# A change to a kernel

A Trainium2 kernel in raw Bass. Each change is traced through the code before it is run; then its result is given, and at the end why.

## The inputs

From the reference program:

~~~python
D_MODEL = 1024
BATCH = 1
SEQ = 512
DEPTH = 1
DEC_BATCH = 8
DEC_SEQ = 1
PAST_LEN = 4096
PAGE_SIZE = 128
N_META = 16
MIX_WIDTH = D_MODEL
SSM_WIDTH = MIX_WIDTH // 2
CONV_WIDTH = MIX_WIDTH - SSM_WIDTH
SSM_GROUP_CH = 16
SSM_GROUPS = SSM_WIDTH // SSM_GROUP_CH
SSM_STATE = 64
CONV_HEADS = 8
CONV_HEAD_DIM = CONV_WIDTH // CONV_HEADS
CONV_K = 3
N_EXPERTS = 32
TOP_K = 4
D_FF = D_MODEL
SWIGLU_LIMIT = 7.0
SWIGLU_ALPHA = 1.702
MOE_BLOCK = 128
EPS = 1e-5
DT_MIN = 1e-3
DT_MAX = 1e-1
kernel_name = "hymba_s5_shortconv_moe_step"
~~~

The reference program's inputs, by name, type and shape:

~~~text
x_prompt: float32 [1, 512, 1024]
x_sample: float32 [8, 1, 1024]
state_ssm_re: float32 [1, 8, 32, 64]
state_ssm_im: float32 [1, 8, 32, 64]
state_conv: float32 [1, 8, 2, 512]
meta_tokens: float32 [16, 1024]
norm_mix: float32 [1, 1024]
w_in: float32 [1, 1024, 2048]
ssm_a_re: float32 [1, 32, 64]
ssm_a_im: float32 [1, 32, 64]
ssm_log_dt: float32 [1, 32]
ssm_b_re: float32 [1, 32, 64, 16]
ssm_b_im: float32 [1, 32, 64, 16]
ssm_c_re: float32 [1, 32, 16, 64]
ssm_c_im: float32 [1, 32, 16, 64]
ssm_d: float32 [1, 512]
w_glu: float32 [1, 512, 512]
b_glu: float32 [1, 512]
conv_w: float32 [1, 3, 512]
norm_out_ssm: float32 [1, 512]
norm_out_conv: float32 [1, 512]
w_out: float32 [1, 1024, 1024]
norm_ffn: float32 [1, 1024]
w_router: float32 [1, 1024, 32]
b_router: float32 [1, 32]
w_gate_up: float32 [1, 32, 1024, 2048]
b_gate_up: float32 [1, 32, 2048]
w_down: float32 [1, 32, 1024, 1024]
b_down: float32 [1, 32, 1024]
norm_final: float32 [1024]
~~~

## The kernel

This version passes the check below. Parts that the changes do not touch are left out, as marked.

~~~python
import math
from contextlib import ExitStack
import concourse.bass as bass
from concourse import mybir
F32 = mybir.dt.float32
F32R = mybir.dt.float32r
BF16 = mybir.dt.bfloat16
I32 = mybir.dt.int32
U32 = mybir.dt.uint32
ALU = mybir.AluOpType
ACT = mybir.ActivationFunctionType
AX_X = mybir.AxisListType.X
P = 128
D = 1024
KD = D // P
NMETA, SEQ, NDEC = 16, 512, 8
NPROMPT = NMETA + SEQ
TOK = NPROMPT + NDEC
NT = (TOK + P - 1) // P
LAST = TOK - (NT - 1) * P
W = 512
MT = W // P
# ... lines 23 to 31 left out
FF = D
EPS = 1e-5
# ... lines 34 to 38 left out
PAIRS = (3, 3, 3, 3)
FIRST_EXTRA = 2 + 2 * PAIRS[0]
TOP = FIRST_EXTRA + 2 + 2 * PAIRS[1]
SECOND_EXTRA = TOP + 1 + 2 * PAIRS[2]
FINAL = SECOND_EXTRA + 2 + 2 * PAIRS[3]
NPOS = FINAL + 1
SMALL_RANK = sum(PAIRS) + 5
QUARTER_RANK = E - 2
RUNS = (2, FIRST_EXTRA + 1, TOP + 1, SECOND_EXTRA + 1)
SMALLS = (0, PAIRS[0], PAIRS[0] + PAIRS[1] + 1, PAIRS[0] + PAIRS[1] + PAIRS[2] + 1)
WIDES = (2, PAIRS[0] + 3, PAIRS[0] + PAIRS[1] + 4, PAIRS[0] + PAIRS[1] + PAIRS[2] + 5)
# ... lines 50 to 56 stand in the diff
SWEEP = [(k, half) for k in range(4) for half in range(2)] + [(k, half) for half in range(2) for k in range(4, 8)]
LOADS = 8
SLOTS = 6
MISS = 4096.0
PC_NF = 36
# ... lines 62 to 64 left out
def rows(i):
    return P if i < NT - 1 else LAST
def refine_rsqrt(nc, done, r, t, v):
    done(nc.vector.reciprocal(r, r))
    done(nc.vector.tensor_tensor(t, r, r, ALU.mult))
    done(nc.vector.tensor_tensor(t, t, v, ALU.mult))
    done(nc.vector.tensor_scalar(t, t, -0.5, 1.5, ALU.mult, ALU.add))
    return nc.vector.tensor_tensor(r, r, t, ALU.mult)
def hybrid_step(nc, a, out):
    scratch = {
        "u": nc.dram_tensor("u_shuffle", [W, CH, YC], F32).ap(),
        "hf": nc.dram_tensor("ffn_in", [TOK, D], F32).ap(),
        "acc": nc.dram_tensor("token_sums", [TOK, D], F32).ap(),
        "bias": nc.dram_tensor("bias_rows", [E, 4, 3, 512], BF16).ap(),
    }
    with ExitStack() as ctx:
# ... lines 81 to 84 left out
        bank = [ctx.enter_context(nc.psum_tensor(f"bank{i}", [P, 512], F32)) for i in range(8)]
        keep = {
            "x": sb(ctx, "x", [P, NT, D]),
# ... lines 88 to 93 left out
        with ExitStack() as st:
            mid = {
                "ymix": sb(st, "ymix", [P, MT, TOK]),
                "cmix": sb(st, "cmix", [P, MT, TOK]),
                "w_out": sb(st, "w_out", [P, KD, D]),
# ... lines 99 to 101 left out
            with ExitStack() as s2:
# ... lines 103 to 105 left out
                landed = keep["landed"]
                experts(nc, a, out, scratch, s2, sb, sem, bank, keep, mid, tables, landed)
def mixer(nc, a, out, scratch, stack, sb, sem, bank, keep, mid):
# ... lines 109 to 112 left out
    flat = keep["ring_lo"][:, :, :].rearrange("p a b -> p (a b)")
    BLK = KD * W
    w_in = flat.rearrange("p (blk k n) -> p blk k n", blk=4, k=KD)
    toep = flat[:, 0:CH * W].rearrange("p (t n) -> p t n", t=CH)
    ZN = GP * NCH
    wb = flat[:, BLK:BLK + 2 * GP * P].rearrange("p (r g n) -> p r g n", r=2, g=GP)
# ... lines 119 to 202 left out
    def _(sp):
# ... lines 204 to 247 left out
        for b in range(2):
            if b == 0:
                sp.wait_ge(s["y_psum"], 8)
# ... lines 251 to 257 left out
    def _(act):
# ... lines 259 to 265 left out
        def root(c):
            lo, hi = FIRST[c]
            act.wait_ge(s["var"], c + 1)
            nc.scalar.activation(ss[:, NT + lo:NT + hi], ss[:, lo:hi], ACT.Sqrt).then_inc(s["root"], 1)
        def scale(i):
            n = rows(i)
            act.wait_ge(s["rstd"], 1 + sum(i >= hi for lo, hi in FIRST))
            nc.scalar.activation(xs[i][0:n], x[0:n, i, :], ACT.Copy, scale=ss[0:n, NT + i:NT + i + 1]).then_inc(s["xs"], 1)
# ... lines 274 to 290 left out
        nc.scalar.activation(sm[:, 1, :], par[:, 2, :], ACT.Exp, scale=float(CH)).then_inc(s["exps"], 1)
        act.wait_ge(s["cleared"], 1)
        for n, m in enumerate(ORDER):
# ... lines 294 to 297 left out
            if m < MT:
# ... lines 299 to 301 left out
                nc.scalar.activation(u_ch[:, m, 0, DEC0:YC], b1[:, NPROMPT - HALF:REST], ACT.Copy).then_inc(proj_free[n % 2], 1)
            else:
                dst = zg[:, m - 4, 2:2 + TOK]
                nc.scalar.activation(dst[:, 0:HALF], b0[:, 0:HALF], ACT.Copy)
                nc.scalar.activation(dst[:, HALF:TOK], b1[:, 0:REST], ACT.Copy).then_inc(proj_free[n % 2], 1)
        act.wait_ge(s["c_psum"], 1)
        act.wait_ge(s["k_psum"], 1)
        nc.scalar.activation(kT, bank[6][:], ACT.Copy).then_inc(s["k_sb"], 1)
        for j in range(8):
            if j == 2:
                act.wait_ge(s["k_psum"], 2)
                nc.scalar.activation(tkern, bank[6][:], ACT.Copy).then_inc(s["k_sb"], 1)
            act.wait_ge(s["pt_psum"], j + 1)
            r, q = j // 4, j % 4
            nc.scalar.activation(wb[:, r, 4 * q:4 * q + 4, :], bank[PT_BANK[j % 3]][:].rearrange("p (g n) -> p g n", g=4), ACT.Copy).then_inc(s["wb"], 1)
        for j in range(8):
            act.wait_ge(s["v_psum"], j + 1)
            nc.scalar.activation(v_sb[:, :, 2 * j:2 * j + 2, :],
                                 bank[4 + j % 2][:, 0:4 * UC].rearrange("p (g r c) -> p r g c", g=2, r=2), ACT.Copy).then_inc(s["v"], 1)
# ... lines 321 to 324 left out
        def y_out(j):
            g0 = j % 2 + 8 * (j // 2)
            act.wait_ge(s["y_psum"], j + 1)
            nc.scalar.activation(y_blk[:, :, :].rearrange("c t (g h) -> c g t h", h=GCH)[:, g0:g0 + 7:2],
                                 bank[4 + j % 2][0:YC, :].rearrange("c (g t h) -> c g t h", g=4, t=CH), ACT.Copy).then_inc(s["y_blk"], 1)
        def take_channels(m):
            for h in range(2):
                act.wait_ge(s["yt_psum"], 2 * m + h + 1)
                c0 = (2 * m + h) * 4 * YC
                nc.scalar.activation(y_ch[:, c0:c0 + 4 * YC], bank[6 + h][:, 0:4 * YC], ACT.Copy).then_inc(s["y_ch"], 1)
        def gelu(m):
            act.wait_ge(s["gel_in"], m + 1)
            g_m = gel[:, m * CH * YC:(m + 1) * CH * YC]
            nc.scalar.activation(g_m, g_m, ACT.Sigmoid, scale=2 * math.sqrt(2 / math.pi)).then_inc(s["gel_sig"], 1)
# ... lines 339 to 374 left out
    def _(pool):
# ... lines 376 to 407 left out
    def _(pe):
# ... lines 409 to 533 left out
        def chunk_outputs(m):
# ... lines 535 to 547 left out
            last.then_inc(s["y_psum"], 2)
# ... lines 549 to 631 left out
    def _(dve):
        count = [0]
        def done(ins):
            count[0] += 1
            ins.then_inc(dve_step, 1)
            dve.wait_ge(dve_step, count[0])
# ... lines 638 to 662 left out
        def variance(c):
            lo, hi = FIRST[c]
            dve.wait_ge(s["ss"], hi)
            ts(ss[:, lo:hi], ss[:, lo:hi], 1.0 / D, ALU.mult, EPS, ALU.add).then_inc(s["var"], 1)
        def inverse(c):
            lo, hi = FIRST[c]
            dve.wait_ge(s["root"], c + 1)
            refine_rsqrt(nc, done, ss[:, NT + lo:NT + hi], ss[:, 2 * NT + lo:2 * NT + hi], ss[:, lo:hi]).then_inc(s["rstd"], 1)
# ... lines 671 to 696 left out
        mag, rho, kk, r, hh, h2, sn, vs, t0, t1, cs, er, ei, er2, ei2, nr, den, cr, ci = (sm[:, i, :] for i in range(19))
# ... lines 698 to 725 left out
        for _ in range(3):
# ... lines 727 to 865 left out
        def sq(m):
# ... lines 867 to 891 left out
        tt(sq(0), sq(0), sq(3), ALU.add).then_inc(s["csq"], 1)
# ... lines 893 to 908 left out
        tt(sq(0), sq(0), sq(MT - 1), ALU.add).then_inc(s["ysq"], 1)
# ... lines 910 to 912 left out
        "slotval": sb(stack, "slotval", [P, NT, E, 2, 3], BF16),
# ... lines 914 to 925 left out
        "quarter": sb(stack, "quarter", [P, 1]),
# ... lines 927 to 950 left out
def router(nc, a, scratch, stack, sb, sem, bank, keep, mid, tb):
# ... lines 952 to 954 left out
    ymix, cmix, w_out = mid["ymix"], mid["cmix"], mid["w_out"]
    xg, onehot = loop_views(mid)[0], loop_views(mid)[1]
    sq = buf("sq", [P, MT, TOK])
# ... lines 958 to 1005 left out
    before = buf("before", [E, 1])
# ... lines 1007 to 1016 left out
    keep["landed"] = [sem(f"landed{j}") for j in range(LOADS)]
    keep["loop"] = {n: sem("e_" + n) for n in "onehot idx x_in xT_psum x_hi x_lo w_hi w_lo sel_psum bias_used".split()}
    e = keep["loop"]
    keep["rest"] = {"onehot": (s["consts"], 1), "sel_psum": (s["first_psum"], 1), "sel": (s["mix_var"], 1), "row": (s["mix_root"], 1),
                    "idx": (s["wr"], 1), "x_in": (sem("rest_x_in"), 0), "xT": (s["count_psum"], 1), "x_s": (s["xg_clear"], 1),
# ... lines 1022 to 1024 left out
    TILES = [NT - 1] + list(range(NT - 1))
# ... lines 1026 to 1048 left out
    def _(sp):
        sp.dma_start(w_r[:], a["w_router"][0].rearrange("(k p) e -> p k e", p=P)).then_inc(s["wr_in"], 16)
        sp.dma_start(b_r[:], a["b_router"].to_broadcast([P, E])).then_inc(s["wr_in"], 16)
        sp.dma_start(gffn[:], a["norm_ffn"].to_broadcast([P, D])).then_inc(s["gffn_in"], 16)
        for c in range(P // E):
            sp.dma_start(bdn[c * E:(c + 1) * E, :], a["b_down"][0]).then_inc(bdn_in, 16)
        for j in range(4):
            weight_load(sp, a, keep, mid, 0, j).then_inc(keep["landed"][j], 16)
        for q, i in enumerate(TILES):
            if q == Q:
                sp.wait_ge(s["mm"], 4 * Q + 3)
                for j in (4, 5):
                    weight_load(sp, a, keep, mid, 0, j).then_inc(keep["landed"][j], 16)
            sp.wait_ge(s["x_new"], 2 * q + 2)
            sp.dma_start(scratch["acc"][i * P:i * P + rows(i), :], x[0:rows(i), i, :]).then_inc(acc_set, 16)
            sp.wait_ge(s["hf"], q + 1)
            sp.dma_start(scratch["hf"][i * P:i * P + rows(i), :], hf[0:rows(i), q % 2, :]).then_inc(hf_stored[q % 2], 16)
# ... lines 1066 to 1072 left out
        for j in range(6, LOADS):
            weight_load(sp, a, keep, mid, 0, j).then_inc(keep["landed"][j], 16)
    @block.gpsimd
    def _(pool):
        g = nc.gpsimd
        steps = [0]
        def done(ins):
            steps[0] += 1
            ins.then_inc(s["pool_step"], 1)
            pool.wait_ge(s["pool_step"], steps[0])
# ... lines 1083 to 1116 left out
    def _(act):
        count = [0]
        def near_rsqrt(out, half, v, signal):
# ... lines 1120 to 1122 left out
            nc.scalar.activation(out, half, ACT.Exp, scale=-0.5).then_inc(signal, 1)
        def take_xT(q):
# ... lines 1125 to 1128 left out
            for c in range(2):
                nc.scalar.activation(xT[:, q % 2, 4 * c:4 * c + 4, 0:n],
                                     bank[4 + c][:].rearrange("p (k t) -> p k t", k=4)[:, :, 0:n], ACT.Copy).then_inc(s["xT"], 1)
        def take_strips(q):
            n = rows(TILES[q])
            act.wait_ge(s["logits"], 2 * q + 1)
            nc.scalar.activation(lT[:, 0:n], bank[6][:, 0:n], ACT.Copy).then_inc(s["xT"], 1)
# ... lines 1136 to 1142 left out
        def root(q):
# ... lines 1144 to 1150 left out
        def spread(q):
            act.wait_ge(s["gates"], q + 1)
            nc.scalar.activation(gate4[:, q], gate[:, TILES[q], :].unsqueeze(1).to_broadcast([P, P // E, E]), ACT.Copy).then_inc(s["gate4"], 1)
        def take_bias(j):
            i, h = TILES[j // 2], j % 2
            act.wait_ge(s["bd_psum"], j + 1)
            nc.scalar.activation(x[0:rows(i), i, h * 512:(h + 1) * 512], bank[BD_BANK[j]][0:rows(i), :], ACT.Copy).then_inc(keep["bd_sb"], 1)
# ... lines 1158 to 1180 left out
        nc.scalar.activation(gT[:, 0:Q * P], bank[0][:], ACT.Copy).then_inc(s["gT"], 1)
# ... lines 1182 to 1191 left out
        nc.scalar.activation(gT[:, Q * P:NT * P], bank[3][:, 0:P], ACT.Copy).then_inc(s["gT"], 1)
        for j in range(5, 2 * Q):
            take_bias(j)
        act.wait_ge(keep["landed"][0], 16)
        nc.scalar.activation(tb["w_hi0"][:, 0, :].rearrange("p (u n) -> p u n", u=2), unit0, ACT.Copy).then_inc(e["w_hi"], 1)
        for j in range(2 * Q, 2 * NT):
            take_bias(j)
        for h in range(2):
            act.wait_ge(*((s["gT_psum"], 3), (e["xT_psum"], 1))[h])
            nc.scalar.activation(tb["x_hi"][:, 4 * h:4 * h + 4, :].rearrange("p k t -> p (k t)"), bank[XT_BANK[h]][:], ACT.Copy).then_inc(e["x_hi"], 1)
    @block.tensor
    def _(pe):
# ... lines 1204 to 1253 left out
        def ranks(q):
            pe.wait_ge(s["mask"], q + 1)
            nc.tensor.matmul(bank[7][:, q * E:(q + 1) * E], tri[:], mask_b[:, TILES[q], :], start=(q == 0), stop=True).then_inc(s["rank_psum"], 1)
# ... lines 1257 to 1298 left out
            last = nc.tensor.matmul(bank[6][:, 200:203], onehot[:, i, :], tb["slotval"][:, i, 0, 0, :], start=(i == 0), stop=(i == NT - 1))
# ... lines 1300 to 1315 left out
            last = nc.tensor.matmul(bank[6][:, 208:214], onehot[:, i, :], tb["slotval"][:, i, 0, :, :].rearrange("p b c -> p (b c)"),
                                    start=(i == 0), stop=(i == NT - 1))
# ... lines 1318 to 1330 left out
    def _(dve):
        v = nc.vector
        steps = [0]
        def done(ins):
            steps[0] += 1
            ins.then_inc(s["step"], 1)
            dve.wait_ge(s["step"], steps[0])
# ... lines 1338 to 1356 left out
        slotval = tb["slotval"]
# ... lines 1358 to 1371 left out
            v.tensor_scalar(tb["quarter"][:], tokv[:, 0:1], Q_SLOTS - 0.5, None, ALU.is_gt)
# ... lines 1373 to 1377 left out
                done(v.scalar_tensor_tensor(out=tb["quarter"][:], in0=tokv[:, 0:1], scalar=c * Q_SLOTS - 0.5, in1=tb["quarter"][:], op0=ALU.is_gt, op1=ALU.add))
# ... lines 1379 to 1391 left out
        def variance(q):
            i, n = TILES[q], rows(TILES[q])
            dve.wait_ge(s["xsq"], 2 * q + 2)
            v.tensor_scalar(row[0:n, 2, i:i + 1], row[0:n, 0, i:i + 1], row[0:n, 1, i:i + 1], EPS, ALU.add, ALU.add).then_inc(s["x_var"], 1)
# ... lines 1396 to 1524 left out
        slot_rows(TILES[Q], TILES[Q] + 1).then_inc(e["onehot"], 1)
# ... lines 1526 to 1530 left out
def experts(nc, a, out, scratch, stack, sb, sem, bank, keep, mid, tb, landed):
# ... lines 1532 to 1540 left out
    x_s = buf("x_s", [P, MT, P])
    h_s = buf("h_s", [P, MT, P])
# ... lines 1543 to 1552 left out
    rest_sel = keep["x"][:, 2, 768:770]
    rest_row = keep["x"][:, 2, 776:777]
    rest_idx = keep["x"][:, 2, 784:785].bitcast(I32)
    x_rest, y_rest, g_rest, u_rest = (keep["x"][:, 1, c * 256:(c + 1) * 256] for c in range(4))
# ... lines 1557 to 1559 left out
    ssf = keep["pcol"][:, 0:3 * NT].rearrange("p (a i) -> p a i", a=3)
    junk = keep["ring_lo"][:, 0:2, :]
    gfin = keep["x"][:, 0, :]
    TILES = keep["tiles"]
# ... lines 1564 to 1566 left out
    t0 = {n: v[1] for n, v in keep["spent"].items()}
# ... lines 1568 to 1575 left out
    r0 = {n: v[1] for n, v in keep["rest"].items()}
# ... lines 1577 to 1599 left out
    def over_expert(eng, b):
        return eng.value_load(tb["over_i"][0:1, 0, bass.ds(b, 1)], min_val=0, max_val=E - 1)
# ... lines 1602 to 1604 left out
    def _(sp):
# ... lines 1606 to 1613 left out
        def load_behind_wide(e, q, lq, small=False):
            (bias_rows_small if small else bias_rows)(e, q)
            for j in range(LOADS):
                sp.wait_ge(s["w_lo"], UNITS * lq + (4, 8, 14, 16, 18, 20, 22, 24)[j])
                weight_load(sp, a, keep, mid, e, j).then_inc(landed[j], 16)
        def load_behind_small(e, q, sq, small=False):
            (bias_rows_small if small else bias_rows)(e, q)
            for j in range(LOADS):
                sp.wait_ge(t["s_used"], t0["s_used"] + LOADS * sq + (j + 1))
                weight_load(sp, a, keep, mid, e, j).then_inc(landed[j], 16)
        def load_behind_rest(e, q, lq):
            bias_rows_small(e, q)
            for j in range(LOADS):
                sp.wait_ge(s["w_lo"], UNITS * lq + (4, 8, 14, 16, 18, 20, 22, 24)[j])
                if j % 4 < 3:
                    sp.wait_ge(r["used"], r0["used"] + 3 * (j // 4) + j % 4 + 1)
                else:
                    done = ("sums", "y_psum")[j // 4]
                    sp.wait_ge(r[done], r0[done] + 1)
                weight_load(sp, a, keep, mid, e, j).then_inc(landed[j], 16)
# ... lines 1634 to 1659 left out
        sp.dma_start(gfin, a["norm_final"].unsqueeze(0).to_broadcast([P, D])).then_inc(t["g_in"], 16)
        overflow(sp, lambda b: load_behind_small(over_expert(sp, b), b + NPOS, b + LAST_SMALL, True))
        sp.wait_ge(t["sums"], t0["sums"] + 1)
        for q, i in enumerate(TILES):
            sp.dma_start(total(q), scratch["acc"][i * P:i * P + rows(i)]).then_inc(x_in[i], 16)
# ... lines 1665 to 1677 left out
    def _(pool):
# ... lines 1679 to 1685 left out
        def scatter(q, side, parts=1):
            pool.wait_ge(s["y_sb"], q + 1)
# ... lines 1688 to 1694 left out
        def gather_rest():
            pool.wait_ge(r["idx"], r0["idx"] + 1)
# ... lines 1697 to 1700 left out
        def scatter_rest():
            pool.wait_ge(r["y_sb"], r0["y_sb"] + 1)
            pool.sem_inc(t["turns"], 1)
            nc.gpsimd.indirect_dma_start(row_parts["acc", 4], bass.IndirectOffsetOnAxis(ap=rest_idx[:, 0:1].bitcast(U32), axis=0),
                                         y_rest, None, bounds_check=4 * TOK - 1, oob_is_err=False,
                                         compute_op=ALU.add).then_inc(r["stored"], 16)
            pool.wait_ge(r["stored"], r0["stored"] + 16)
# ... lines 1708 to 1711 left out
        def add_bias(q):
            i = TILES[q]
            pool.wait_ge(keep["bd_sb"], 2 * (q + 1))
            pool.dma_start(scratch["acc"][i * P:i * P + rows(i), :], keep["x"][0:rows(i), i, :], accum_op=ALU.add).then_inc(keep["bd_added"], 16)
# ... lines 1716 to 1725 left out
        def pair(run, i, side, next_parts=2):
# ... lines 1727 to 1729 left out
            scatter(q, side, 2)
            gather(q + 2, next_parts)
            added(q)
            scatter(q + 1, 1 - side)
# ... lines 1734 to 1741 left out
        gather(TOP)
        gather_rest()
        added(TOP - 2)
        scatter(TOP - 1, 1, 2)
        gather(TOP + 1, 2)
        added(TOP - 1)
        scatter_rest()
        scatter(TOP, 0)
# ... lines 1750 to 1758 left out
        gather(FINAL, 4)
        added(FINAL - 2)
        scatter(FINAL - 1, 0, 4)
        added(FINAL - 1)
        gather(NPOS, 4)
        more = more_blocks(pool)
        scatter(FINAL, 1, 4)
# ... lines 1766 to 1771 stand in the diff
            if j >= 16 and j % 2 == 0:
                act.wait_ge(landed[j // 2 - 4], 16 * loads)
            elif j < 16 and SWEEP[j][1] == 0 and SWEEP[j][0] % 2 == 0:
                act.wait_ge(landed[SWEEP[j][0] // 2], 16 * loads)
            if not first:
                act.wait_ge(s["w_used"], UNITS * lq + (j + 1 - SLOTS))
            nc.scalar.activation(high(j), raw(j), ACT.Copy).then_inc(s["w_hi"], 1)
        def take_x(q):
            act.wait_ge(s["xT_psum"], q + 1)
            for h in range(2):
                nc.scalar.activation(x_hi[:, 4 * h:4 * h + 4, :].rearrange("p k t -> p (k t)"), bank[6 + h][:], ACT.Copy).then_inc(s["x_hi"], 1)
        def take_x_small(q):
            act.wait_ge(s["xT_psum"], q + 1)
            nc.scalar.activation(x_s[:, :, :].rearrange("p j t -> p (j t)"), bank[6][:], ACT.Copy).then_inc(t["x_s"], 1)
        def take_x_quarter(q):
            act.wait_ge(s["xT_psum"], q + 1)
            nc.scalar.activation(x_s[:, 0:2, :].rearrange("p j t -> p (j t)"), bank[6][:, 0:256], ACT.Copy).then_inc(t["x_s"], 1)
        def gated(q, lq, half):
            act.wait_ge(s["w_used"], UNITS * lq + (12, 16)[half])
# ... lines 1791 to 1793 left out
        def take_h(q, half):
            act.wait_ge(s["hT_psum"], 2 * q + half + 1)
            nc.scalar.activation(h_hi[:, 4 * half:4 * half + 4, :].rearrange("p k t -> p (k t)"), bank[6 + half][:], ACT.Copy).then_inc(s["h_hi"], 1)
        def take_y(q, side, banks, widths):
            act.wait_ge(s["y_out"], q + 1)
            act.wait_ge(s["curd"], q + 1)
            for h, (b, n) in enumerate(zip(banks, widths)):
                last = nc.scalar.activation(yo[:, h * 512:h * 512 + n], bank[b][:, 0:n], ACT.Copy, scale=gate_cur[:, side:side + 1])
            last.then_inc(s["y_sb"], 1)
            act.wait_ge(s["y_sb"], q + 1)
            act.sem_inc(s["y_free"], 1)
        def wide(q, side, lq, next_parts, loads):
            for j in range(SLOTS, UNITS):
                if j == 17:
                    gated(q, lq, 0)
                elif j == 20:
                    take_h(q, 0)
                elif j == 21:
                    gated(q, lq, 1)
                elif j == 23:
                    take_h(q, 1)
                split(loads, lq, j)
            if next_parts == 4:
                take_x_quarter(q + 1)
            elif next_parts == 2:
                take_x_small(q + 1)
            else:
                split(loads + 1, lq + 1, 0)
                take_x(q + 1)
                for j in range(1, SLOTS):
                    split(loads + 1, lq + 1, j)
            act.wait_ge(s["w_used"], UNITS * lq + UNITS)
            take_y(q, side, [4, 5], [512, 512])
        def rest_gated():
            act.wait_ge(r["sums"], r0["sums"] + 1)
            nc.scalar.activation(g_rest, bank[7][:, 0:256], ACT.Gelu_apprx_sigmoid).then_inc(r["sig"], 1)
# ... lines 1830 to 1857 stand in the diff
                else:
                    act.wait_ge(t["s_used"], t0["s_used"] + LOADS * sq + 4)
                c = slice(256 * half, 256 * half + 256)
                nc.scalar.activation(g_sb[:, c], bank[2 * half][:, 0:256], ACT.Gelu_apprx_sigmoid).then_inc(s["sig"], 1)
                act.wait_ge(s["hT_psum"], 2 * q + half + 1)
                nc.scalar.activation(h_s[:, 2 * half:2 * half + 2, :].rearrange("p j t -> p (j t)"), bank[5][:, c], ACT.Copy).then_inc(s["h_hi"], 1)
            split(loads + 1, lq, 0)
            split(loads + 1, lq, 1)
# ... lines 1866 to 1871 stand in the diff
            split(loads + 1, lq, 5)
        def quarter_hidden(q, sq, turned):
            act.wait_ge(t["s_used"], t0["s_used"] + LOADS * sq + 4)
            nc.scalar.activation(g_sb[:, 0:256], bank[0][:, 0:256], ACT.Gelu_apprx_sigmoid).then_inc(s["sig"], 2)
            act.wait_ge(s["hT_psum"], 2 * q + 2)
            nc.scalar.activation(h_s[:, 0:2, :].rearrange("p j t -> p (j t)"), turned[:, 0:256], ACT.Copy).then_inc(s["h_hi"], 2)
        def quarter(q, sq, side=0):
            quarter_hidden(q, sq, bank[5])
            act.wait_ge(t["s_used"], t0["s_used"] + LOADS * sq + LOADS)
            take_y(q, side, [4], [256])
            take_x_quarter(q + 1)
# ... lines 1883 to 1887 left out
        def pair(run, i, side, next_parts=2):
            q = RUNS[run] + 2 * i
            small(q, side, i + SMALLS[run], q + 1, i + WIDES[run])
            wide(q + 1, 1 - side, i + WIDES[run], next_parts, q + 2)
        with act.Fori(0, PAIRS[0] - 1) as i:
            pair(0, i, 0)
        pair(0, PAIRS[0] - 1, 0, 1)
# ... lines 1895 to 1902 stand in the diff
        pair(2, PAIRS[2] - 1, 1, 1)
        wide(SECOND_EXTRA, 1, WIDES[3] - 1, 2, SECOND_EXTRA + 1)
        with act.Fori(0, PAIRS[3] - 1) as i:
            pair(3, i, 0)
        pair(3, PAIRS[3] - 1, 0, 4)
        quarter(FINAL - 1, LAST_SMALL - 1)
        quarter(FINAL, LAST_SMALL, 1)
        overflow(act, lambda b: quarter(b + NPOS, b + (LAST_SMALL + 1)))
        def square(q):
            i, n = TILES[q], rows(TILES[q])
            act.wait_ge(x_in[i], 48 if i in (0, NT - 1) else 32)
            if q >= 2:
                act.wait_ge(t["sq"], t0["sq"] + q - 1)
            nc.scalar.activation(junk[0:n, q % 2], total(q), ACT.Square, accum_out=ssf[0:n, 2, i:i + 1]).then_inc(t["sq"], 1)
        nc.scalar.preload_act_table(ACT.Sqrt)
        square(0)
        for q, i in enumerate(TILES):
            n = rows(i)
            if 1 <= q < NT - 1:
                square(q + 1)
            act.wait_ge(t["var"], t0["var"] + q + 1)
            nc.scalar.activation(ssf[0:n, 0, i:i + 1], ssf[0:n, 2, i:i + 1], ACT.Sqrt).then_inc(t["root"], 1)
# ... lines 1925 to 1927 left out
    def _(pe):
        def select(e, q, b=7):
            pe.wait_ge(s["onehot"], q + 1)
            for i in range(NT):
                last = nc.tensor.matmul(bank[b][:, 0:6], onehot[:, i, :], tb["slotval"][:, i, bass.ds(e, 1), :, :].rearrange("p a b c -> p (a b c)"),
                                        start=(i == 0), stop=(i == NT - 1))
            last.then_inc(s["sel_psum"], 1)
        def select_rest(e):
            pe.wait_ge(r["onehot"], r0["onehot"] + 1)
            for i in range(NT):
                last = nc.tensor.matmul(bank[7][:, 8:14], onehot[:, i, :], tb["slotval"][:, i, bass.ds(e, 1), :, :].rearrange("p a b c -> p (a b c)"),
                                        start=(i == 0), stop=(i == NT - 1))
            last.then_inc(r["sel_psum"], 1)
        def rest_x_transposes():
            pe.wait_ge(r["x_in"], r0["x_in"] + 16)
# ... lines 1943 to 1956 left out
        def products(lq, j):
            k, half = SWEEP[j] if j < 16 else (0, 0)
            v_hi, v_lo, k, b = (x_hi, x_lo, k, 2 * half) if j < 16 else (h_hi, h_lo, j - 16, 4)
            pe.wait_ge(s["w_lo"], UNITS * lq + (j + 1))
# ... lines 1961 to 1964 left out
            last.then_inc(s["w_used"], 1)
        def set_bias(q):
            pe.wait_ge(t["bias_in"], 64 * q + (t0["bias_in"] + 64))
            for c, b in enumerate((0, 2, 1, 3)):
# ... lines 1969 to 1978 left out
        def set_bias_rest():
            pe.wait_ge(r["bias"], r0["bias"] + 64)
# ... lines 1981 to 1991 left out
        def wide(q, lq, e_next, next_parts):
            pe.wait_ge(s["x_lo"], lq + 1)
            for j in range(UNITS):
                if j == 6:
                    select(e_next, q + 1)
# ... lines 1997 to 2004 left out
                if j == 20:
                    pe.wait_ge(s["h_lo"], 2 * lq + 2)
                    x_transposes(q + 1, next_parts)
                    {1: set_bias, 2: set_bias_small, 4: set_bias_quarter}[next_parts](q + 1)
# ... lines 2009 to 2015 stand in the diff
                    select(e_next, q + 1, 6)
# ... lines 2017 to 2039 stand in the diff
                                        gu[:, k, :, c // 2, 256 * (c % 2):256 * (c % 2) + 256], start=False, stop=(k == KD - 1))
            if k == KD - 1:
                last.then_inc(r["sums"], 1)
            elif k % 2 == 1:
                last.then_inc(r["used"], 1)
        def rest_h_transposes():
            pe.wait_ge(r["h"], r0["h"] + 1)
# ... lines 2047 to 2049 left out
        def rest_down(k):
            for c in range(4):
                last = nc.tensor.matmul(bank[1][32 * c:32 * c + 32, 0:256], hs_rest[:, k % 2, 32 * (k // 2):32 * (k // 2) + 32],
                                        ring_hi[:, k, 256 * c:256 * c + 256], start=(k == 0), stop=(k == KD - 1))
            if k == KD - 1:
                last.then_inc(r["y_psum"], 1)
            elif k % 2 == 1:
                last.then_inc(r["used"], 1)
        def quarter_gate_up(k):
            for c in range(4):
                last = nc.tensor.matmul(bank[0][32 * c:32 * c + 32, :], x_s[:, k % 2, 32 * (k // 2):32 * (k // 2) + 32],
# ... lines 2061 to 2068 left out
        def quarter_down(k, sums):
            for c in range(4):
                last = nc.tensor.matmul(sums[32 * c:32 * c + 32, 0:256], h_s[:, k % 2, 32 * (k // 2):32 * (k // 2) + 32],
# ... lines 2072 to 2074 left out
            elif k % 2 == 1:
                last.then_inc(t["s_used"], 1)
        def small_gate_up(sq, half, k):
            for u in range(2):
                last = nc.tensor.matmul(bank[2 * half][64 * u:64 * u + 64, :], x_s[:, k % 4, 64 * (k // 4):64 * (k // 4) + 64],
# ... lines 2080 to 2084 left out
        def small_down(k):
            half, u0, c = k // 4, (k % 4) // 2, k % 2
            for u in range(2):
                last = nc.tensor.matmul(bank[4][64 * u:64 * u + 64, :], h_s[:, 2 * half + c, 64 * u0:64 * u0 + 64],
                                        ring_hi[:, k, 512 * u:512 * u + 512], start=(k == 0), stop=(k == KD - 1))
            if k % 2 == 1:
                last.then_inc(t["s_used"], 1)
        def small_h_transposes(q, half):
            pe.wait_ge(s["h"], 2 * q + half + 1)
            for c in range(2):
# ... lines 2095 to 2101 stand in the diff
                    pe.wait_ge(landed[k // 2], 16 * loads)
# ... lines 2103 to 2108 stand in the diff
            for k in range(KD):
                if k % 2 == 0:
                    pe.wait_ge(landed[4 + k // 2], 16 * loads)
                quarter_down(k, bank[4])
            pe.wait_ge(s["idx"], q + 2)
            x_transposes(q + 1, 4)
        def small(q, sq, loads, e_next, with_rest=False):
            pe.wait_ge(t["x_s"], t0["x_s"] + sq + 1)
            for k, half in SWEEP:
                if half == 0 and k % 2 == 0:
                    pe.wait_ge(landed[k // 2], 16 * loads)
                if half == 1 and k == 7:
                    pe.wait_ge(s["y_free"], q + 1)
                    small_h_transposes(q, 0)
                small_gate_up(sq, half, k)
                if half == 0 and k == 1:
                    select(e_next, q + 1)
                if with_rest and half == 0 and k == 3:
                    select_rest(e_next)
            pe.wait_ge(s["h_hi"], 2 * q + 1)
            for k in range(KD):
                if k % 2 == 0:
                    pe.wait_ge(landed[4 + k // 2], 16 * loads)
                if k == 3:
                    small_h_transposes(q, 1)
                if k == 4:
                    pe.wait_ge(s["h_hi"], 2 * q + 2)
                    pe.wait_ge(s["idx"], q + 2)
                    x_transposes(q + 1, 1)
                    set_bias(q + 1)
                    if with_rest:
                        rest_x_transposes()
                small_down(k)
        def over(b):
            set_bias_quarter(b + NPOS)
            quarter(b + NPOS, b + (LAST_SMALL + 1), b + (NPOS + 1), over_expert(pe, b + 1))
        wide(0, 0, expert_at(pe, 1), 1)
        wide(1, 1, expert_at(pe, 2), 2)
        def pair(run, i, next_parts=2):
            q = RUNS[run] + 2 * i
            small(q, i + SMALLS[run], q + 1, expert_at(pe, q + 1))
# ... lines 2150 to 2156 left out
        small(TOP - 1, BEFORE_TOP, TOP, expert_at(pe, TOP), True)
        wide_with_rest(TOP, TOP_WIDE, expert_at(pe, TOP + 1))
        with pe.Fori(0, PAIRS[2] - 1) as i:
            pair(2, i)
        pair(2, PAIRS[2] - 1, 1)
        wide(SECOND_EXTRA, WIDES[3] - 1, expert_at(pe, SECOND_EXTRA + 1), 2)
        with pe.Fori(0, PAIRS[3] - 1) as i:
            pair(3, i)
# ... lines 2165 to 2171 stand in the diff
        v = nc.vector
        def pick(e, base, parts):
            slots = tb[{1: "iota_s", 2: "iota_h", 4: "iota_q"}[parts]]
            v.scalar_tensor_tensor(out=onehot, in0=tb["rank"][:, :, bass.ds(e, 1)].to_broadcast([P, NT, P]), scalar=base,
                                   in1=slots[:].unsqueeze(1).to_broadcast([P, NT, P]),
# ... lines 2177 to 2185 left out
        def part_row(sq, parts):
            dve.wait_ge(t["row"], t0["row"] + sq + 1)
            v.tensor_scalar(idx_next[:], row_f[:], float(parts), tb["upper" if parts == 2 else "quarter"][:, 0:1], ALU.mult, ALU.add).then_inc(s["idx"], 1)
        def keep_slots(q, side):
            v.tensor_copy(row_cur[:, side:side + 1], idx_next[:])
            v.tensor_copy(gate_cur[:, side:side + 1], sel[:, 1:2]).then_inc(s["curd"], 1)
            dve.wait_ge(s["curd"], q + 1)
        def split(lq, j):
            dve.wait_ge(s["w_hi"], UNITS * lq + (j + 1))
# ... lines 2195 to 2207 left out
        def swiglu(q, lq, half):
            dve.wait_ge(s["w_used"], UNITS * lq + (12, 16)[half])
# ... lines 2210 to 2219 left out
        def next_slots(q, side, parts, sq, blocks_back=2, b=7):
            if blocks_back == 1:
                dve.wait_ge(s["y_out"], q + 1)
            elif blocks_back == 2:
                dve.wait_ge(s["y_out"], q)
            keep_slots(q, side)
            take_slots(q + 1, parts, b)
            if parts > 1:
                part_row(sq, parts)
        def wide(q, side, lq, e_next, next_parts, next_sq=None, blocks_back=2):
            pick(e_next, zero[:, 0:1], next_parts)
            for j in range(SLOTS, UNITS):
# ... lines 2232 to 2247 left out
        def rest_slots(e):
# ... lines 2249 to 2251 left out
            dve.wait_ge(r["sel_psum"], r0["sel_psum"] + 1)
            v.tensor_reduce(rest_sel[:], bank[7][:, 8:14].rearrange("p (a c) -> p a c", a=2), AX_X, ALU.add).then_inc(r["sel"], 1)
            dve.wait_ge(r["sel"], r0["sel"] + 1)
            v.tensor_scalar(rest_row[:], rest_sel[:, 0:1], MISS, tb["spare"][:, 0:1], ALU.add, ALU.min).then_inc(r["row"], 1)
            dve.wait_ge(r["row"], r0["row"] + 1)
            v.tensor_scalar(rest_idx[:], rest_row[:], 4.0, tb["quarter"][:, 0:1], ALU.mult, ALU.add).then_inc(r["idx"], 1)
        def small(q, side, lq, e_next, with_rest=False):
            pick(e_next, zero[:, 0:1], 1)
            next_slots(q, side, 1, None)
            if with_rest:
                rest_slots(e_next)
            small_swiglu(q, 0)
            small_swiglu(q, 1)
            split(lq, 0)
            split(lq, 1)
            take_x(lq)
            for j in range(2, SLOTS):
                split(lq, j)
# ... lines 2270 to 2274 left out
        def rest_swiglu():
            dve.wait_ge(r["sig"], r0["sig"] + 1)
            v.tensor_scalar(u_rest, bank[7][:, 256:512], LIMIT + 1.0, 1.0 - LIMIT, ALU.min, ALU.max).then_inc(r["clip"], 1)
            dve.wait_ge(r["clip"], r0["clip"] + 1)
            v.scalar_tensor_tensor(out=h_rest, in0=g_rest, scalar=GATE_MAX, in1=u_rest, op0=ALU.min, op1=ALU.mult).then_inc(r["h"], 1)
        def wide_with_rest(q, side, lq, e_next, next_sq):
            pick(e_next, zero[:, 0:1], 2)
            for j in range(SLOTS, UNITS):
                if j == 11:
                    next_slots(q, side, 2, next_sq, b=6)
                elif j == 17:
                    rest_swiglu()
                    swiglu(q, lq, 0)
                elif j == 20:
                    take_h(q, 0)
                elif j == 21:
                    swiglu(q, lq, 1)
                elif j == 23:
                    take_h(q, 1)
                split(lq, j)
        def last_quarter(q, side, sq, e_next, base):
            pick(e_next, base, 4)
            next_slots(q, side, 4, sq + 1)
            quarter_swiglu(q)
        def quarter(q, sq, e_next, base):
            pick(e_next, base, 4)
            quarter_swiglu(q)
            next_slots(q, 0, 4, sq + 1, blocks_back=1)
        def over(b):
            quarter(b + NPOS, b + (LAST_SMALL + 1), over_expert(dve, b + 1), tb["over_base"][:, bass.ds(b + 1, 1)])
# ... lines 2305 to 2310 left out
        def pair(run, i, side, next_parts=2):
            q = RUNS[run] + 2 * i
            small(q, side, i + WIDES[run], expert_at(dve, q + 1))
            wide(q + 1, 1 - side, i + WIDES[run], expert_at(dve, q + 2), next_parts, i + (SMALLS[run] + 1))
# ... lines 2315 to 2320 left out
        small(TOP - 1, 1, TOP_WIDE, expert_at(dve, TOP), True)
        wide_with_rest(TOP, 0, TOP_WIDE, expert_at(dve, TOP + 1), SMALLS[2])
# ... lines 2323 to 2329 left out
        last_quarter(FINAL - 1, 0, LAST_SMALL - 1, expert_at(dve, FINAL), zero[:, 0:1])
        last_quarter(FINAL, 1, LAST_SMALL, over_expert(dve, 0), tb["over_base"][:, 0:1])
        overflow(dve, over)
        count = [0]
        def done(ins):
# ... lines 2335 to 2361 stand in the diff
        "b_gate_up", "w_down", "b_down", "norm_final"]
_OUTS = [("y_p", (1, SEQ, D)), ("y_s", (NDEC, 1, D)), ("re_p", (1, 1, GROUPS, NS)), ("im_p", (1, 1, GROUPS, NS)),
         ("conv_p", (1, 1, 2, W)), ("re_s", (1, NDEC, GROUPS, NS)), ("im_s", (1, NDEC, GROUPS, NS)), ("conv_s", (1, NDEC, 2, W))]
def kernel(**inputs):
    import numpy as np
# ... lines 2367 to 2377 left out
    return tuple(r.results[0][f"out_{n}"] for n, _ in _OUTS)
~~~

## The check

Each version is built for the chip and then run in the instruction-level simulator with its race detector on. The run must end, and the outputs must be finite and agree with the reference within bounds. A version can fail by a data race, a semaphore race, a deadlock, NaN or inf, wrong values, a read of memory that it has not written, or a refusal by the build. The simulator fills memory that was never written with NaN and refuses most reads of bytes that still belong to an earlier tile.

## Change 1, to the kernel above

~~~diff
--- before.py
+++ after.py
@@ -50,7 +50,6 @@
 TOP_WIDE, BEFORE_TOP = WIDES[2] - 1, SMALLS[2] - 1
 LAST_SMALL = sum(PAIRS) + 2
 REST_AFTER = {0: 0, 1: 1, 4: 2, 5: 3, 8: 4, 9: 5, 10: 6, 11: 7}
-REST_DOWN_AFTER = {18: (0,), 19: (1, 2), 20: (3,), 21: (4,), 22: (5,), 23: (6, 7)}
 NOVER = TOK * TOPK // Q_SLOTS + 1
 Q_TILES = TOK // Q_SLOTS + 1
 UNITS = 24
@@ -1766,6 +1765,10 @@
         added(FINAL)
         overflow(pool, over, more)
         pool.sem_inc(t["sums"], 1)
+        for q, i in enumerate(TILES):
+            n = rows(i)
+            pool.wait_ge(t["sq"], t0["sq"] + q + 1)
+            nc.gpsimd.tensor_scalar(ssf[0:n, 2, i:i + 1], ssf[0:n, 2, i:i + 1], 1.0 / D, EPS, ALU.mult, ALU.add).then_inc(t["var"], 1)
     @block.scalar
     def _(act):
         def split(loads, lq, j, first=False):
@@ -1830,28 +1833,32 @@
         def take_rest_h():
             act.wait_ge(r["hT"], r0["hT"] + 1)
             nc.scalar.activation(hs_rest[:, :, :].rearrange("p j t -> p (j t)"), bank[7][:, 0:256], ACT.Copy).then_inc(r["h_s"], 1)
+        def take_rest_y():
+            act.wait_ge(r["y_psum"], r0["y_psum"] + 1)
+            nc.scalar.activation(y_rest, bank[1][:, 0:256], ACT.Copy, scale=rest_sel[:, 1:2]).then_inc(r["y_sb"], 1)
         def wide_with_rest(q, side, lq, loads):
             for j in range(SLOTS, UNITS):
                 if j == 17:
                     rest_gated()
                     gated(q, lq, 0)
-                elif j == 19:
+                elif j == 18:
                     take_rest_h()
                 elif j == 20:
                     take_h(q, 0)
                 elif j == 21:
                     gated(q, lq, 1)
+                elif j == 22:
+                    take_rest_y()
                 elif j == 23:
                     take_h(q, 1)
                 split(loads, lq, j)
             take_x_small(q + 1)
-            act.wait_ge(r["y_psum"], r0["y_psum"] + 1)
-            nc.scalar.activation(y_rest, bank[1][:, 0:256], ACT.Copy, scale=rest_sel[:, 1:2]).then_inc(r["y_sb"], 1)
+            act.wait_ge(s["w_used"], UNITS * lq + UNITS)
             take_y(q, side, [4, 5], [512, 512])
         def take_x_rest():
             act.wait_ge(r["xT"], r0["xT"] + 1)
             nc.scalar.activation(xs_rest[:, :, :].rearrange("p j t -> p (j t)"), bank[5][:, 0:256], ACT.Copy).then_inc(r["x_s"], 1)
-        def small(q, side, sq, loads, lq):
+        def small(q, side, sq, loads, lq, with_rest=False):
             for half in range(2):
                 if half == 0:
                     act.wait_ge(t["s_first"], t0["s_first"] + sq + 1)
@@ -1866,6 +1873,8 @@
             take_x(q + 1)
             split(loads + 1, lq, 2)
             split(loads + 1, lq, 3)
+            if with_rest:
+                take_x_rest()
             act.wait_ge(t["s_used"], t0["s_used"] + LOADS * sq + LOADS)
             take_y(q, side, [4], [512])
             split(loads + 1, lq, 4)
@@ -1895,8 +1904,7 @@
         wide(FIRST_EXTRA, 0, WIDES[1] - 1, 2, FIRST_EXTRA + 1)
         with act.Fori(0, PAIRS[1]) as i:
             pair(1, i, 1)
-        small(TOP - 1, 1, BEFORE_TOP, TOP, TOP_WIDE)
-        take_x_rest()
+        small(TOP - 1, 1, BEFORE_TOP, TOP, TOP_WIDE, True)
         wide_with_rest(TOP, 0, TOP_WIDE, TOP + 1)
         with act.Fori(0, PAIRS[2] - 1) as i:
             pair(2, i, 1)
@@ -2009,7 +2017,6 @@
                 products(lq, j)
         def wide_with_rest(q, lq, e_next):
             pe.wait_ge(s["x_lo"], lq + 1)
-            pe.wait_ge(r["x_s"], r0["x_s"] + 1)
             set_bias_rest()
             for j in range(UNITS):
                 if j == 6:
@@ -2017,23 +2024,26 @@
                 if j == 14:
                     pe.wait_ge(s["idx"], q + 2)
                     h_transposes(q, 0)
-                if j == 15:
                     rest_h_transposes()
                 if j == 16:
+                    pe.wait_ge(r["h_s"], r0["h_s"] + 1)
+                    for k in range(KD):
+                        if k % 2 == 0:
+                            pe.wait_ge(landed[4 + k // 2], 16 * (q + 1))
+                        rest_down(k)
                     pe.wait_ge(s["h_lo"], 2 * lq + 1)
                     pe.wait_ge(s["y_free"], q + 1)
                 if j == 18:
-                    pe.wait_ge(r["h_s"], r0["h_s"] + 1)
                     h_transposes(q, 1)
                 if j == 20:
                     pe.wait_ge(s["h_lo"], 2 * lq + 2)
                     x_transposes(q + 1, 2)
                     set_bias_small(q + 1)
                 products(lq, j)
+                if j == 0:
+                    pe.wait_ge(r["x_s"], r0["x_s"] + 1)
                 if j in REST_AFTER:
                     rest_gate_up(REST_AFTER[j])
-                for k in REST_DOWN_AFTER.get(j, ()):
-                    rest_down(k)
         def rest_gate_up(k):
             for c in range(4):
                 last = nc.tensor.matmul(bank[7][32 * c:32 * c + 32, :], xs_rest[:, k % 2, 32 * (k // 2):32 * (k // 2) + 32],
@@ -2095,7 +2105,11 @@
                 o = 256 * half + c * P
                 last = nc.tensor.transpose(bank[5][:, o:o + P], h_sb[:, 256 * half + c:256 * half + 255 + c:2], ident[:])
             last.then_inc(s["hT_psum"], 1)
-        def quarter(q, sq, loads, e_next):
+        def idle_products(n):
+            flat = tb["slotval"][:, :, :, :, :].rearrange("p i e a c -> p (i e a c)")
+            for _ in range(n):
+                nc.tensor.matmul(bank[3][:], flat[:, 0:P], flat[:, 0:512], start=True, stop=True)
+        def quarter(q, sq, loads, e_next, warm=False):
             pe.wait_ge(t["x_s"], t0["x_s"] + sq + 1)
             for k in range(KD):
                 if k % 2 == 0:
@@ -2103,6 +2117,8 @@
                 quarter_gate_up(k)
                 if k == 1:
                     select(e_next, q + 1)
+                if warm and k in (1, 3, 5):
+                    idle_products(10)
             pe.wait_ge(s["y_free"], q + 1)
             quarter_h_transposes(q, bank[5])
             pe.wait_ge(s["h_hi"], 2 * q + 2)
@@ -2165,7 +2181,7 @@
         pair(3, PAIRS[3] - 1, 4)
         quarter(FINAL - 1, LAST_SMALL - 1, FINAL, expert_at(pe, FINAL))
         set_bias_quarter(FINAL)
-        quarter(FINAL, LAST_SMALL, FINAL + 1, over_expert(pe, 0))
+        quarter(FINAL, LAST_SMALL, FINAL + 1, over_expert(pe, 0), True)
         overflow(pe, over)
     @block.vector
     def _(dve):
@@ -2335,27 +2351,22 @@
             count[0] += 1
             ins.then_inc(t["step"], 1)
             dve.wait_ge(t["step"], t0["step"] + count[0])
-        def variance(q):
-            i, n = TILES[q], rows(TILES[q])
-            dve.wait_ge(t["sq"], t0["sq"] + q + 1)
-            v.tensor_scalar(ssf[0:n, 2, i:i + 1], ssf[0:n, 2, i:i + 1], 1.0 / D, EPS, ALU.mult, ALU.add).then_inc(t["var"], 1)
         def inverse(q):
             i, n = TILES[q], rows(TILES[q])
+            root, near, var = (ssf[0:n, c, i:i + 1] for c in range(3))
             dve.wait_ge(t["root"], t0["root"] + q + 1)
-            done(refine_rsqrt(nc, done, ssf[0:n, 0, i:i + 1], ssf[0:n, 1, i:i + 1], ssf[0:n, 2, i:i + 1]))
+            done(v.reciprocal(near, root))
+            done(v.scalar_tensor_tensor(out=var, in0=var, scalar=near, in1=near, op0=ALU.mult, op1=ALU.mult))
+            done(v.scalar_tensor_tensor(out=root, in0=var, scalar=-3.0, in1=near, op0=ALU.add, op1=ALU.mult))
         def output(q):
             i, n = TILES[q], rows(TILES[q])
             v.scalar_tensor_tensor(out=total(q), in0=total(q), scalar=ssf[0:n, 0, i:i + 1], in1=gfin[0:n, :],
                                    op0=ALU.mult, op1=ALU.mult).then_inc(t["fin"], 1)
         dve.wait_ge(t["g_in"], t0["g_in"] + 16)
-        variance(0)
+        done(v.tensor_scalar(gfin, gfin, -0.5, None, ALU.mult))
         for q in range(NT):
-            if 1 <= q < NT - 1:
-                variance(q + 1)
             inverse(q)
             output(q)
-            if q == 0:
-                variance(1)
 _INS = ["x_prompt", "x_sample", "state_ssm_re", "state_ssm_im", "state_conv", "meta_tokens", "norm_mix", "w_in",
         "ssm_a_re", "ssm_a_im", "ssm_log_dt", "ssm_b_re", "ssm_b_im", "ssm_c_re", "ssm_c_im", "ssm_d", "w_glu", "b_glu",
         "conv_w", "norm_out_ssm", "norm_out_conv", "w_out", "norm_ffn", "w_router", "b_router", "w_gate_up",
~~~

### Trace

1. Hunks in order.
- Constants: `REST_DOWN_AFTER` removed.
- Pool tail: a loop waits `t["sq"]`, rewrites `ssf[0:n, 2, i]`, increments `t["var"]`.
- ACT `wide_with_rest`: `take_rest_h` (bank 7) moves from j=19 to 18; the `y_rest` copy (bank 1) moves from the end to j=22; a `w_used` wait precedes `take_y`.
- ACT `small`: `take_x_rest` (bank 5, `xs_rest`) moves before `take_y`, only for TOP-1.
- PE `wide_with_rest`: the `x_s` wait moves behind `products(lq, 0)`; `rest_h_transposes` moves to j=14; all eight `rest_down` (bank 1) move to j=16 with `landed[4..7]` waits.
- PE `quarter`: `idle_products` (bank 3, `slotval`) for FINAL.
- DVE tail: `variance` removed, shorter `inverse`, `gfin` scaled by -0.5.

2. Removed name. `REST_DOWN_AFTER` was read only in the deleted PE loop in the printed code. PE still runs `rest_down(k)` for k=0..7 once each, so `r["used"]` gets 3 from gate/up (k=1,3,5) and 3 from down, then `y_psum` one. SP waits in `load_behind_rest` are used 1,2,3, `sums`, used 4,5,6, `y_psum`. The counts match.

3. PE at j=14 of block TOP=16. Can `rest_h_transposes` stall for ever? It needs `r["h"]`, which DVE gives in `rest_swiglu` at its j=17, before `swiglu(q, lq, 0)`. That needs ACT `rest_gated`, which needs `r["sums"]`, raised after `products(lq, 11)`. DVE reaches j=17 with splits through 16. ACT split 16 needs `w_used` 11 and split 17 needs 12; PE has done products 0..13, giving 14. No cycle.

4. ACT j=18: `take_rest_h` waits `r["hT"]`, raised by PE at j=14. PE then runs products 14 and 15 (`w_lo` 15, 16 available) and at j=16 waits `r["h_s"]`, which ACT raises before split 18. ACT splits 18, 19, 20, 21 need `w_used` 13..16, all reached by product 15. PE's `h_lo` 2lq+1 wait needs ACT's `take_h(q, 0)` at j=20, fed by bank 6 already transposed. The order runs forward.

5. ACT j=22: `r["y_psum"]` comes from `rest_down(7)`, which sits before PE's `h_lo` wait. Its `landed[7]` wait of 16*(16+1)=272 agrees with ACT's `loads` = TOP+1 = 17. SP issued these loads behind small block TOP-1, so none awaits block TOP. Can SP overwrite `ring_hi` before PE reads it? Slot 4 reload needs `r["used"]` 4, raised by `rest_down(1)`; slot 7 needs `y_psum`. Closed for every slot.

6. Bank 1. It holds the half-0 up sums, read by DVE `swiglu`. `rest_down(0)` with `start=True` now precedes the `h_lo` wait. Is the read finished? `rest_down` follows `r["h_s"]`, which follows `rest_h_transposes`, which PE issues after `h_transposes(q, 0)`; that transposes the product of half 0. Its wait is in left-out lines, but the small version prints the pattern `pe.wait_ge(s["h"], 2 * q + half + 1)`, and the data itself requires it. The half-0 `h` exists only after the bank 1 read. Products 14 to 23 write banks 2 and 3, then 4 and 5, so bank 1 keeps its rest sums. Small blocks use `bank[2 * half]`, 0 and 2. The next bank 1 writer is `set_bias` in block TOP+1, after `h_hi` waits that ACT meets after `take_rest_y`.

7. Bank 7. `h_transposes(q, 1)` writes it at j=18. PE passed `r["h_s"]` at j=16, so ACT's read by `take_rest_h` is complete. `rest_h_transposes` overwrites columns read by `rest_gated` and shares bank 7 with the read in `rest_swiglu`, both finished before `r["h"]`. `set_bias_rest` now runs without the `x_s` wait; the former contents of bank 7 are the x transposes, whose readers end before `x_lo` lq+1, still waited on. The rest selection at columns 8:14 was read by DVE before `small_swiglu`, hence before PE's `h_hi` waits.

8. Bank 5. `rest_x_transposes` fills 0:256; `products` touch bank 5 only from j=16, after the `x_s` wait following product 0. The first `rest_gate_up(0)` also comes after that wait. Closed.

9. `take_x_rest` moved before ACT's wait on `s_used`. PE raises `r["xT"]` at k=4, before `small_down(4..7)` read `h_s`. Does `xs_rest` share `h_s`? Its definition is left out; the printed `rest_sel` begins at column 768 of `keep["x"][:, 2]`, leaving 3*256 floats for three rest buffers, which suggests separate storage. No printed line shows an alias. For progress: `x_in` comes from `gather_rest`, which Pool issues before `added(TOP - 2)` and `scatter(TOP - 1, ...)`, so it does not depend on ACT's later `take_y`.

10. `take_y` in block TOP reads banks 4 and 5. Formerly `y_psum` after product 23 covered it. Now `UNITS * lq + UNITS` means all 24 products of this wide block are complete, which covers the last write. `y_rest` is written earlier, but `scatter_rest` waits for `y_sb` and nothing else printed uses those columns in this block.

11. `idle_products`. `slotval` is BF16 with 5*32*2*3 = 960 elements per partition, so 0:512 fits; the full slices merge contiguously. Output 128x512 FP32 is one bank. Are all elements written? NPOS is 32 and `select` contracts all 128 partitions for each chosen expert, so the passing selections already read the table. Bank 3's last reader is `swiglu` half 1 of the last wide block, and PE waited on `h_lo` 2lq+2 there. Quarters use 0, 4, 5 and 7 in the printed lines. Bank 0's open group is not touched: the Trainium skill's PSUM page confines `first_mm` clearing to the output's own bank.

12. Tail, order. q=0: ACT `square(0)` raises `sq` to t0+1; Pool writes column 2 and raises `var`; ACT takes the root; DVE waits `root`. q=1 needs `square(1)`, formerly needed by DVE's `variance(1)` too; its call is in left-out lines. q=2: `square(3)` precedes the wait for `var` t0+3, which Pool gives after `sq` t0+3. q=4: no new square, n=24. DVE's removed `sq` wait had covered reads of `total(q)` and column 2; the chain sq, Pool, var, ACT, root, DVE orders both. Pool's operands are SBUF only, as required of GpSimd, and its immediates need no cross-core data.

13. Tail, arithmetic. near = 1/root; var becomes v*near²; root becomes (v*near² - 3)*near. With `gfin` times -0.5 the product is near*(1.5 - 0.5*v*near²), the former refinement. Each step is wrapped in `done`, so the VectorE stale-scalar hazard that the Trainium skill describes is met by a semaphore. The `gfin` scaling follows the `g_in` wait and is itself awaited. The generator gives columns 0, 1, 2 as root, near, var.

14. Forecast: no fault is established. The riskiest access is `rest_down` into bank 1 at j=16, closed by `pe.wait_ge(r["h_s"], r0["h_s"] + 1)` behind the half-0 transposes. Residual risk lies in the unseen storage of `xs_rest`. The version should pass.

Verdict before the run: it passes the check (chance of passing: 85 in 100).

### Result

The version passed the check. It also gave the right result on a Trainium2 chip.

## Why change 1 passed

A near version failed with a data race:

~~~text
RaceCondition: Single-core race (core 0)
READ(w_out) without proper synchronization with prior op WRITE(w_out) that updates landed5 to 272, but this READ only waited on landed5 >= 256. The prior op is SDMA packets on HWDGE queue of SP (qSPDynamicHW) engines 0,1,2,3,4,5,6,7,8,9,10,11,12,13,14,15 (#267 on engine 0).
Prior Instruction I-3482 :  SP DMACopy out=[dt.float32@w_out_set+2048:[[8192, 128], [1, 2048]], R64[SP_bcreg0_lo:SP_bcreg0_hi]] in=[dt.float32@in_w_down_set:R[SP_tmp_3480][[2048, 128], [1, 2048]], R64[SP_bcreg0_lo:SP_bcreg0_hi]] queue=qSPDynamicHW mode=Copy oob_is_err=True cce_op=AluOpType.bypass single_packet=False ant_dge_precooked=True  update:S[landed5]+=16
[cut]
~~~

From that version to this one:

~~~diff
--- before.py
+++ after.py
@@ -2029,4 +2029,6 @@
                     pe.wait_ge(r["h_s"], r0["h_s"] + 1)
                     for k in range(KD):
+                        if k % 2 == 0:
+                            pe.wait_ge(landed[4 + k // 2], 16 * (q + 1))
                         rest_down(k)
                     pe.wait_ge(s["h_lo"], 2 * lq + 1)
~~~

The riskiest move puts all eight `rest_down(k)` calls at j=16. In the passing kernel `REST_DOWN_AFTER` placed them after products 18 to 23. `products` waits `w_lo` for its own unit, and ACT's `split` had by then waited `landed[j // 2 - 4]`. So `rest_down(2)`, issued after product 19, was ordered behind `landed[5]` through split 18.

At j=16 that chain is too short. PE has waited `w_lo` only through unit 15. The `h_s` it waits for is raised by `take_rest_h` before ACT's split 18, so it carries `landed[4]` from split 16 but not `landed[5]`. The near version lacked the direct waits. Its message fits: the DMA into `w_out` at element 2048 for 2048 elements covers k=2 and 3 of the `w_down` half and raises `landed5` to 272, while the read had only 256. The reader is very likely `rest_down(2)`; the message does not print its instruction.

TOP is 16, so `pe.wait_ge(landed[4 + k // 2], 16 * (q + 1))` asks for 272 before each pair k. The deciding rule comes from the message and the code. The Trainium skill's DMA page adds that only the full increment means the data has landed. The near version on a chip: not run.

The trace in hindsight. The forecast was right. Step 5 decided it, but only partly: it recounted 16*(16+1)=272 and matched it to ACT's `loads`, yet used the waits to exclude a stall and never said that they order the weight reads which `w_lo` used to cover. Step 14 then named bank 1 as the riskiest access, while the near version's race was on `w_out`. Step 11 is false where it lists the quarters' banks as 0, 4, 5 and 7: `take_x_quarter`, called in ACT's `quarter`, reads `bank[6]`; bank 3 stays free in the printed lines, so its conclusion is not changed. Step 12 gives n=24 for q=4, but the only printed order, `TILES = [NT - 1] + list(range(NT - 1))` in the router, puts the tile of 24 rows at q=0 and one of 128 rows at q=4; the assignment of `keep["tiles"]` is left out, and the order of waits does not depend on it. Step 6 leaned on left-out lines for the half-0 transposes, step 12 on a left-out `square(1)` call, and step 9 guessed that `xs_rest` does not share `h_s`. The pass shows no conflict reported in those places.

To carry over. When matmuls move earlier in an unrolled schedule, list for each weight slot the DMA wait that the old position inherited through other engines' semaphores, and check that the new position still has it or waits on the DMA semaphore directly.
